# A change to a kernel

A Trainium2 kernel in raw Bass. Each change is traced through the code before it is run; then its result is given, and at the end why.

## The inputs

From the reference program:

~~~python
D_MODEL = 1024
BATCH = 1
SEQ = 1024
DEPTH = 1
DEC_BATCH = 8
DEC_SEQ = 8
PAST_LEN = 4096
PAGE_SIZE = 128
HEAD_DIM = 64
N_ATT_HEADS = 8
ATT_BRANCHES = ((128, 1), (512, 4), (2048, 16))
MAX_WINDOW = 2048
ROPE_THETA = 500000.0
ROPE_DIM = HEAD_DIM // 4
N_RET_HEADS = 4
RET_QK_DIM = 64
RET_V_DIM = 128
RET_THETA = 10000.0
RET_CHUNK = 128
ATT_WIDTH = N_ATT_HEADS * HEAD_DIM
RET_QK_WIDTH = N_RET_HEADS * RET_QK_DIM
RET_V_WIDTH = N_RET_HEADS * RET_V_DIM
MIX_WIDTH = ATT_WIDTH + RET_V_WIDTH
IN_WIDTH = 3 * ATT_WIDTH + 2 * RET_QK_WIDTH + 2 * RET_V_WIDTH
D_FF = 4 * D_MODEL
EPS = 1e-6
kernel_name = 'hybrid_dilated_attn_retention_decode_step'
F32 = jnp.float32
_drawn_inputs = setup_inputs
def setup_inputs(seed: int = 0) -> dict:
    key = jax.random.key(seed)
    ks = jax.random.split(key, 16)
    cache_len = min(MAX_WINDOW, PAST_LEN)
    def nrm(k, shape, s):
        return jax.random.normal(k, shape, F32) * s
    return {
        'x_prompt': nrm(ks[0], (BATCH, SEQ, D_MODEL), 1.0),
        'x_sample': nrm(ks[1], (DEC_BATCH, DEC_SEQ, D_MODEL), 1.0),
        'c_prompt': nrm(ks[2], (BATCH, D_MODEL), 1.0),
        'c_sample': nrm(ks[3], (DEC_BATCH, D_MODEL), 1.0),
        'cache_k': nrm(ks[4], (DEPTH, DEC_BATCH, cache_len, N_ATT_HEADS, HEAD_DIM), 1.0),
        'cache_v': nrm(ks[5], (DEPTH, DEC_BATCH, cache_len, N_ATT_HEADS, HEAD_DIM), 1.0),
        'state_ret': nrm(ks[6], (DEPTH, DEC_BATCH, N_RET_HEADS, RET_QK_DIM, RET_V_DIM), 1.0),
        'w_ada': nrm(ks[7], (DEPTH, D_MODEL, 6 * D_MODEL), 0.5 * D_MODEL ** -0.5),
        'b_ada': nrm(ks[8], (DEPTH, 6 * D_MODEL), 0.02),
        'w_in': nrm(ks[9], (DEPTH, D_MODEL, IN_WIDTH), D_MODEL ** -0.5),
        'ret_gain': 1.0 + nrm(ks[10], (DEPTH, RET_V_WIDTH), 0.02),
        'w_out': nrm(ks[11], (DEPTH, MIX_WIDTH, D_MODEL), MIX_WIDTH ** -0.5),
        'w_ff1': nrm(ks[12], (DEPTH, D_MODEL, D_FF), D_MODEL ** -0.5),
        'w_ff2': nrm(ks[13], (DEPTH, D_FF, D_MODEL), D_FF ** -0.5),
        'w_ada_f': nrm(ks[14], (D_MODEL, 2 * D_MODEL), 0.5 * D_MODEL ** -0.5),
        'b_ada_f': nrm(ks[15], (2 * D_MODEL,), 0.02),
    }
def setup_inputs(seed=0):
    import zlib
    import numpy as np
    out = dict(_drawn_inputs(seed))
    spreads = {}
    factors = {'cache_k': 3.201, 'ret_gain': 8.0}
    for name, (base, spread) in spreads.items():
        noise = np.random.default_rng([zlib.crc32(name.encode()), seed]).standard_normal(out[name].shape)
        drawn = base * np.exp(spread * noise) if base else spread * noise
        out[name] = __import__('jax').numpy.asarray(drawn.astype(out[name].dtype))
    for name, factor in factors.items():
        out[name] = (out[name] * factor).astype(out[name].dtype)
    return out
~~~

## The kernel

This version passes the check below. Parts that the changes do not touch are left out, as marked.

~~~python
import math
from contextlib import ExitStack
import numpy as np
import concourse.bass as bass
from concourse import mybir
F32 = mybir.dt.float32
F32R = mybir.dt.float32r
ALU = mybir.AluOpType
ACT = mybir.ActivationFunctionType
ds = bass.ds
P = 128
D = 1024
KT = D // P
S = 1024
# ... lines 15 to 26 left out
SH_A, SC_A, G_A, SH_F, SC_F, G_F, SH_L, SC_L = range(8)
FIRST_MODS = 2
COLUMNS_OF = {SH_A: 0, SC_A: 1, SH_F: 2, SC_F: 3}
# ... lines 30 to 52 left out
def constants():
    f = np.float32
    c = {"ident": np.eye(P, dtype=f)}
# ... lines 56 to 108 left out
class Stage:
# ... lines 110 to 114 left out
    def sb(self, name, shape, dt=F32):
        return self.ctx.enter_context(self.nc.sbuf_tensor(f"{self.name}_{name}", shape, dt))
# ... lines 117 to 125 left out
def stage_modulation(nc, io, ps, ident, mod_p, x, xs, ss, c_parts):
    st = Stage(nc, "mod")
    CHUNKS = FIRST_MODS * D // CH
    with st.ctx:
# ... lines 130 to 139 left out
        block = st.block()
        @block.sync
        def _(sp):
            sp.dma_start(crow[0:1, :], io["c_prompt"]).then_inc(c_in, 16)
            sp.dma_start(crow[1:NC, :], io["c_sample"]).then_inc(c_in, 16)
            sp.dma_start(ident[:], io["ident"]).then_inc(c_in, 16)
# ... lines 146 to 150 left out
            sp.dma_start(xs[:], io["x_sample"].rearrange("b t d -> (b t) d")).then_inc(x_in[TT], 16)
# ... lines 152 to 159 left out
        def _(pe):
            pe.wait_ge(dve, 4)
            for k in range(KT):
                last = pe.transpose(ps[:, 7, k * 10:k * 10 + NC], srow[:, k * P:(k + 1) * P], ident[0:NC, 0:NC])
# ... lines 164 to 171 left out
            for k in range(FIRST_MODS * KT):
                mm = pe.transpose(ps[:, 6, k * 10:k * 10 + NC], mrow[:, k * P:(k + 1) * P], ident[0:NC, 0:NC])
            mm.then_inc(mod_turned, 1)
        @block.vector
        def _(dve_):
# ... lines 177 to 188 left out
            dve_.memset(ss[:], 0.0).then_inc(squared, 1)
            dve_.wait_ge(squared, 1)
            def squares(t):
# ... lines 192 to 194 left out
                dve_.tensor_tensor_reduce(sq[t % 2][:], x[:, t, :], x[:, t, :], 1.0, 0.0, ALU.mult, ALU.add,
                                          ss[:, 0, t:t + 1]).then_inc(squared, 1)
# ... lines 197 to 205 left out
            steps.done(dve_.tensor_copy(mod_p[:, 0:FIRST_MODS, :],
# ... lines 207 to 209 left out
            dve_.tensor_tensor_reduce(sq[0][0:NS, :], xs[:], xs[:], 1.0, 0.0, ALU.mult, ALU.add,
                                      ss[0:NS, 0, TT:TT + 1]).then_inc(squared, 1)
def load_columns(eng, io, mod_p, vectors, sem):
    for m in vectors:
        eng.dma_start(mod_p[:, COLUMNS_OF[m], :], io["mod"][0, m * D:(m + 1) * D].rearrange("(k p) -> p k", p=P),
# ... lines 215 to 222 left out
def rms_rows(steps, act_ready, root_ready, T, n, nth=1):
    dve, ss, v, r, t = steps.eng, T["ss"], T["v"], T["r"], T["t"]
    steps.wait()
    steps.then(dve.tensor_scalar(v[:, 0:n], ss[:, 0:n], 1.0 / D, EPS, ALU.mult, ALU.add))
# ... lines 227 to 229 left out
    steps.then(dve.tensor_tensor(ss[:, 0:n], r[:, 0:n], r[:, 0:n], ALU.mult))
    steps.then(dve.tensor_tensor(ss[:, 0:n], ss[:, 0:n], v[:, 0:n], ALU.mult))
    steps.then(dve.tensor_scalar(ss[:, 0:n], ss[:, 0:n], -0.5, 1.5, ALU.mult, ALU.add))
    steps.then(dve.tensor_tensor(r[:, 0:n], r[:, 0:n], ss[:, 0:n], ALU.mult))
def norm_part(st, block, io, ps, ident, mod_p, z_hi, z_lo, zs, sh, sc, jsh, jsc, x, xs, ss, scs, shs, zf,
              sp_extra=None, act_extra=None, pool_extra=None):
    T = {n: st.sb(f"norm_{n}", [P, 16]) for n in ("v", "r", "t", "ss")}
    s_in, dve, v_ready, root = (st.sem(n) for n in ("s_in", "dve", "v_ready", "root"))
    r_ready, xn_dve, xn_act, xs_ready, turned, zf_ready, hi_ready, lo_dve, lo_pool = (
        st.sem(n) for n in ("r_ready", "xn_dve", "xn_act", "xs_ready", "turned", "zf_ready", "hi_ready", "lo_dve", "lo_pool"))
# ... lines 240 to 242 left out
    def _(sp):
        if sp_extra:
            sp_extra(sp)
        for dst, m in ((scs, sc), (shs, sh)):
            load_rows(sp, io, None, dst, m, s_in)
    def low_part(eng, u, done):
        h, k = units[u]
        cols = slice(h * CH, (h + 1) * CH)
        eng.wait_ge(hi_ready, u + 1)
        eng.tensor_tensor(z_lo[:, k, cols], zf[u % 4], z_hi[:, k, cols].bitcast(F32), ALU.subtract).then_inc(done, 1)
    @block.scalar
    def _(act):
        act.wait_ge(v_ready, 1)
        act.activation(T["t"][:, 0:9], T["v"][:, 0:9], ACT.Sqrt).then_inc(root, 1)
        act.wait_ge(r_ready, 1)
        for t in range(1, TT, 2):
            act.mul(x[:, t, :], x[:, t, :], T["r"][:, t:t + 1]).then_inc(xn_act, 1)
        if act_extra:
            act_extra(act)
        for u, (h, k) in enumerate(units):
            act.wait_ge(zf_ready, u + 1)
            act.copy(z_hi[:, k, h * CH:(h + 1) * CH], zf[u % 4]).then_inc(hi_ready, 1)
        act.wait_ge(zs_turned, 1)
        act.copy(zs[:, :, 0:NS], ps[:, 7, :].rearrange("p (k n) -> p k n", n=NS)).then_inc(zs_hi, 1)
    @block.gpsimd
    def _(pool):
        if pool_extra:
            pool_extra(pool)
        for u in range(1, len(units), 2):
            low_part(pool, u, lo_pool)
    @block.vector
    def _(dve_):
        steps = Steps(dve_, dve)
        steps.done(dve_.tensor_scalar(mod_p[:, jsc, :], mod_p[:, jsc, :], 1.0, None, ALU.add))
        steps.then(dve_.tensor_tensor(T["ss"][:, 0:9], ss[:, 0, 0:9], ss[:, 1, 0:9], ALU.add))
        rms_rows(steps, v_ready, root, T, 9)
        dve_.sem_inc(r_ready, 1)
        for t in range(0, TT, 2):
            dve_.tensor_scalar(x[:, t, :], x[:, t, :], T["r"][:, t:t + 1], None, ALU.mult).then_inc(xn_dve, 1)
        def sample():
            dve_.wait_ge(s_in, 16 * 16)
            steps.then(dve_.tensor_scalar(scs, scs, 1.0, None, ALU.add))
            steps.then(dve_.scalar_tensor_tensor(out=xs[:], in0=xs[:], scalar=T["r"][0:NS, 8:9], in1=scs,
                                                 op0=ALU.mult, op1=ALU.mult))
            dve_.tensor_tensor(xs[:], xs[:], shs, ALU.add).then_inc(xs_ready, 1)
        for u, (h, k) in enumerate(units):
            dve_.wait_ge(turned, u + 1)
            if u >= 4 and u % 2:
                dve_.wait_ge(lo_pool, u // 2 - 1)
            elif u >= 4:
                dve_.wait_ge(lo_dve, u // 2 - 1)
            dve_.tensor_scalar(zf[u % 4], ps[:, u % 6, :], mod_p[:, jsc, k:k + 1], mod_p[:, jsh, k:k + 1],
                               ALU.mult, ALU.add).then_inc(zf_ready, 1)
            if u == KT:
                sample()
            if u % 2:
                low_part(dve_, u - 1, lo_dve)
        dve_.wait_ge(zs_hi, 1)
        dve_.tensor_tensor(zs[:, :, NS:P], ps[:, 7, :].rearrange("p (k n) -> p k n", n=NS),
                           zs[:, :, 0:NS].bitcast(F32), ALU.subtract).then_inc(zf_ready, 1)
    @block.tensor
    def _(pe):
        for u, (h, k) in enumerate(units):
            pe.wait_ge(xn_dve, 2 * (h + 1))
            pe.wait_ge(xn_act, 2 * (h + 1))
            if u >= 6:
                pe.wait_ge(zf_ready, u - 5)
            for j in range(4):
                mm = pe.transpose(ps[:, u % 6, j * P:(j + 1) * P], x[:, 4 * h + j, k * P:(k + 1) * P], ident[:])
            mm.then_inc(turned, 1)
        pe.wait_ge(xs_ready, 1)
        for k in range(KT):
            mm = pe.transpose(ps[:, 7, k * NS:(k + 1) * NS], xs[:, k * P:(k + 1) * P], ident[0:NS, 0:NS])
# ... lines 316 to 321 stand in the diff
        eng.wait_ge(sem, count)
def stage_projection(nc, io, ps, ident, mod_p, z_hi, z_lo, zs, x, xs_room, ss, c_parts):
    st = Stage(nc, "inp")
    w_dram, out = io["w_in"], io["proj"]
    NCH = IN_W // CH
    OUTS = TT + 1
    BANKS, ROWS = 6, 2
    QUARTERS = 4
    quarter = lambda q: slice(q * KT // QUARTERS, (q + 1) * KT // QUARTERS)
    ADA = (6 - FIRST_MODS) * D // AW_CH
    PIECES = ADA + 2 * D // AW_CH
    PER = PIECES // NCH
    assert PIECES == NCH * PER and 2 * PER == TT
    with st.ctx:
        raw = [x[:, s * TT // 2:(s + 1) * TT // 2, :].rearrange("p t (a c) -> p (t a) c", c=CH) for s in range(2)]
        w_hi = [st.sb(f"whi{s}", [P, KT, CH], F32R) for s in range(2)]
        w_lo = [st.sb(f"wlo{s}", [P, KT, CH], F32R) for s in range(2)]
        row = [st.sb(f"row{s}", [P, CH]) for s in range(ROWS)]
        room = st.sb("room", [P, 2 * KT * AW_CH])
        a_hi, a_lo = (st.sb(n, [P, KT, AW_CH], F32R) for n in ("a_hi", "a_lo"))
        a_raw = [room[:, s * KT * AW_CH:(s + 1) * KT * AW_CH].rearrange("p (k c) -> p k c", k=KT) for s in range(2)]
        a_row = [xs_room[0:NC, s * AW_CH:(s + 1) * AW_CH] for s in range(2)]
        a_low = [xs_room[0:NC, (2 + s) * AW_CH:(3 + s) * AW_CH] for s in range(2)]
        raw_in = [[st.sem(f"raw_in{s}_{q}") for q in range(QUARTERS)] for s in range(2)]
        raw_free, w_free, w_hi_done, made, bank_free, a_hi_done, a_ready, a_made, a_low_done, added, a_sum = (
            st.sem(n) for n in ("raw_free", "w_free", "w_hi_done", "made", "bank_free", "a_hi_done", "a_ready", "a_made",
                                "a_low_done", "added", "a_sum"))
        row_free = [st.sem(f"row_free{s}") for s in range(ROWS)]
        a_in, stored = ([st.sem(f"{n}{s}") for s in range(2)] for n in ("a_in", "stored"))
        wv = w_dram.rearrange("o (k p) n -> p (o k) n", p=P)
        ada = io["w_ada"].rearrange("o (k p) n -> p (o k) n", p=P)
        ada_f = io["w_ada_f"].rearrange("(k p) n -> p k n", p=P)
        xs = xs_room[0:NS, :]
# ... lines 355 to 362 stand in the diff
                eng.dma_start(raw[s][:, quarter(q), :],
                              wv[:, quarter(q), ds(i * 2 * CH + s * CH, CH)]).then_inc(raw_in[s][q], 16)
        @block.sync
        def _(sp):
            def load(s, w, b, col):
                sp.dma_start(a_raw[s], w[:, :, ds(col, AW_CH)]).then_inc(a_in[s], 16)
                sp.dma_start(a_row[s], b[ds(col, AW_CH)].partition_broadcast(NC)).then_inc(a_in[s], 16)
            def store(t, s, col):
                sp.wait_ge(a_sum, t + 1)
                sp.dma_start(io["mod"][:, ds(col, AW_CH)], a_row[s]).then_inc(stored[s], 16)
            first, last = FIRST_MODS * D, 6 * D
            sp.sem_inc(raw_free, 2 * QUARTERS)
            wait_all(sp, half_read)
            load_weights(sp, 0, 0)
            wait_all(sp, x_read)
            load_weights(sp, 0, 1)
            wait_all(sp, z_ready)
            load(0, ada_f, io["b_ada_f"], 0)
            load(1, ada_f, io["b_ada_f"], AW_CH)
            for t in range(2):
                store(t, t, last + t * AW_CH)
                sp.wait_ge(stored[t], 16)
                load(t, ada, io["b_ada"][0], first + t * AW_CH)
            with sp.Fori(1, ADA // 2) as i:
                for s in range(2):
                    to, fro = sp.snap(i * 2 * AW_CH + (first + (s - 2) * AW_CH)), sp.snap(i * 2 * AW_CH + (first + s * AW_CH))
                    store(2 * i + s, s, to)
                    sp.wait_ge(stored[s], 16 * i + 16)
                    load(s, ada, io["b_ada"][0], fro)
            for t in range(ADA, PIECES):
                s = t % 2
                store(t, s, first + (t - 2) * AW_CH if t < ADA + 2 else last + (t - ADA) * AW_CH)
                sp.wait_ge(stored[s], 16 * (t // 2) + 16)
                if t + 2 < PIECES:
                    load(s, ada_f, io["b_ada_f"], (t + 2 - ADA) * AW_CH)
        @block.vector
        def _(dve):
            def split(i, s):
                dve.wait_ge(w_free, 2 * i + s + 1)
                for q in range(QUARTERS):
                    k = quarter(q)
                    dve.wait_ge(raw_in[s][q], 16 * i + 16)
                    dve.tensor_copy(w_hi[s][:, k, :], raw[s][:, k, :]).then_inc(w_hi_done, 1)
                    dve.wait_ge(w_hi_done, QUARTERS * (2 * i + s) + q + 1)
                    dve.tensor_tensor(w_lo[s][:, k, :], raw[s][:, k, :], w_hi[s][:, k, :].bitcast(F32),
                                      ALU.subtract).then_inc(raw_free, 1)
            def pieces(i, s):
                for j in range(PER):
                    t = PER * (2 * i + s) + j
                    dve.wait_ge(a_low_done, t + 1)
                    dve.tensor_tensor(a_row[j % 2], ps[0:NC, 6 + j % 2, 0:AW_CH], a_row[j % 2], ALU.add).then_inc(added, 1)
                    dve.wait_ge(added, t + 3)
                    dve.tensor_tensor(a_row[j % 2], a_row[j % 2], a_low[j % 2], ALU.add).then_inc(a_sum, 1)
            dve.sem_inc(added, 2)
            split(0, 0)
            with dve.Fori(0, NCH // 2 - 1) as i:
                split(i, 1)
                pieces(i, 0)
                split(i + 1, 0)
                pieces(i, 1)
            split(NCH // 2 - 1, 1)
            pieces(NCH // 2 - 1, 0)
            pieces(NCH // 2 - 1, 1)
        @block.gpsimd
        def _(pool):
            with pool.Fori(0, PIECES // 2) as i:
                for s in range(2):
                    pool.wait_ge(a_hi_done, 2 * i + s + 1)
                    pool.tensor_tensor(a_lo[:], a_raw[s], a_hi[:].bitcast(F32), ALU.subtract).then_inc(a_ready, 1)
        @block.tensor
        def _(pe):
            pe.sem_inc(w_free, 2)
            wait_all(pe, z_ready)
            with pe.Fori(0, NCH // 2) as i:
                for s in range(2):
                    for o in range(OUTS):
# ... lines 439 to 441 left out
                        if o < TT:
                            parts = ((z_hi, w_hi), (z_hi, w_lo), (z_lo, w_hi))
                            cols = slice(o * P, (o + 1) * P)
                        else:
                            parts = ((zs, w_hi), (zs, w_lo))
# ... lines 447 to 467 left out
        def _(act):
# ... lines 469 to 489 left out
            wait_all(act, z_ready)
# ... lines 491 to 501 left out
def banks(ps, first, n):
    return ps[:, first:first + n, :].rearrange("p b c -> p (b c)")
def stage_prompt_attention(nc, io, ps, ident, mix_hi, mix_lo):
    st = Stage(nc, "att", clear=True)
    UNITS = 2 * TT
    HALF = HD // 8
    with st.ctx:
# ... lines 509 to 534 left out
        block = st.block()
# ... lines 536 to 568 left out
        def _(pe):
# ... lines 570 to 572 left out
            with pe.Fori(0, 2) as i:
                for s in range(2):
# ... lines 575 to 586 left out
                    def turn(u):
                        pe.wait_ge(prob_done, base + u + 1)
                        for k in range(unit(u)[1] + 1):
                            mm = pe.transpose(banks(ps, 4, 2)[:, k * P:(k + 1) * P], prob[u % 3][:, k * P:(k + 1) * P], ident[:])
# ... lines 591 to 598 left out
                    def turn_heads(s, part):
                        pe.wait_ge(roped, 6 * (2 * i + s) + 6)
                        for t in range(TT):
                            mm = pe.transpose(banks(ps, 2 * part, 2)[:, t * P:(t + 1) * P], qk[s][:, part * TT + t, :], ident[:])
# ... lines 603 to 741 left out
def stage_prompt_retention(nc, io, ps, ident, mix_hi, mix_lo):
    st = Stage(nc, "ret")
    W2 = 2 * RV
    with st.ctx:
# ... lines 746 to 781 left out
        block = st.block()
# ... lines 783 to 922 left out
        def _(pe):
            def turn(src, first, sem):
                for t in range(TT):
                    mm = pe.transpose(banks(ps, first, 2)[:, t * P:(t + 1) * P], src(t), ident[:])
# ... lines 927 to 992 left out
def stage_sample_heads(nc, io, ps, ident, mix_s, q_blocks, kT_new, K, k_in):
    st = Stage(nc, "smp", clear=True)
    QC, VC, GC = 3 * AW, 3 * AW + 2 * RH * RD, 3 * AW + 2 * RH * RD + RH * RV
    with st.ctx:
# ... lines 997 to 1023 left out
        block = st.block()
# ... lines 1025 to 1114 left out
        def _(pe):
            pe.wait_ge(roped, 1)
            for c in range(8):
                mm = pe.transpose(ps[:, 0, c * NS:(c + 1) * NS], x[:, c * P:(c + 1) * P], ident[0:NS, 0:NS])
            mm.then_inc(att_turned, 1)
            pe.wait_ge(rotated, 1)
            for c in range(2 * RH):
                mm = pe.transpose(ps[:, 1, c * NS:(c + 1) * NS], twice[:, c].rearrange("p a d -> p (a d)"), ident[0:NS, 0:NS])
# ... lines 1123 to 1141 left out
            for h in range(RH):
                mm = pe.transpose(ps[:, 2, h * NS:(h + 1) * NS], on[:, h * RV:(h + 1) * RV], ident[0:NS, 0:NS])
            mm.then_inc(o_turned, 1)
def stage_sample_attention(nc, io, ps, ident, mix_s, q_blocks, kT_new, K, k_in):
    st = Stage(nc, "cache")
    CHUNKS = ((0, 4), (4, 4), (8, 2))
    PAIRS = DB // 2
    with st.ctx:
# ... lines 1150 to 1167 left out
        block = st.block()
        @block.sync
        def _(sp):
# ... lines 1171 to 1173 left out
            def values(i, b, first=False):
                if not first:
# ... lines 1176 to 1179 left out
            values(0, 0, first=True)
            values(0, 1, first=True)
# ... lines 1182 to 1191 left out
        def _(pe):
            def turn(i, n):
                b, (first, count) = n // 3, CHUNKS[n % 3]
                if n % 3 == 0:
                    pe.wait_ge(k_in[b], 16 * 7 * i + 16 * 7)
                for c in range(4):
                    for t in range(count):
                        mm = pe.transpose(ps[:, c, t * P:(t + 1) * P], K[b][:, first + t, c * P:(c + 1) * P], ident[:])
                mm.then_inc(turned, 1)
            def scores(i, n):
                b, (first, count) = n // 3, CHUNKS[n % 3]
# ... lines 1203 to 1212 left out
            def turn_probs(j):
                pe.wait_ge(exp_done, j + 1)
                for t in range(KTILES + 1):
                    w = P if t < KTILES else DS
                    out = ps[:, t // 4, (t % 4) * P:(t % 4 + 1) * P] if t < KTILES else ps[0:DS, 3, 0:P]
                    mm = pe.transpose(out, prob[:, t * P:t * P + w], ident[:])
# ... lines 1219 to 1233 left out
            def turn_rows(j):
                pe.wait_ge(rows_done, j + 1)
                for c in range(4):
                    mm = pe.transpose(ps[:, 7, c * P:(c + 1) * P], rows[:, c * P:(c + 1) * P], ident[:])
                mm.then_inc(rows_turned, 1)
            def pair(i, first=False):
                j = i - 1
                turn(i, 0)
                for n in range(6):
                    pe.wait_ge(kT_act, 6 * i + n + 1)
                    pe.wait_ge(kT_dve, 6 * i + n + 1)
                    if n == 0 and not first:
# ... lines 1246 to 1253 left out
                    if n in (1, 2) and not first:
                        values(j, n - 1)
                    if n == 4 and not first:
                        turn_rows(j)
            pair(0, first=True)
# ... lines 1259 to 1272 left out
        def _(act):
# ... lines 1274 to 1285 left out
            def pair(i, first=False):
                j = i - 1
                if not first:
# ... lines 1289 to 1291 left out
                for n in range(6):
# ... lines 1293 to 1295 left out
                    if n == 0 and not first:
                        take_probs(j)
                if not first:
                    take_rows(j)
            pair(0, first=True)
# ... lines 1301 to 1309 left out
        def _(dve):
# ... lines 1311 to 1334 left out
            def pair(i, first=False):
                j = i - 1
                if not first:
                    softmax_top(j)
                for n in range(6):
# ... lines 1340 to 1347 left out
                    if n == 0 and not first:
                        take_probs(j)
                    if n == 3 and not first:
                        scale_rows(j)
                if not first:
                    take_rows(j)
            pair(0, first=True)
# ... lines 1355 to 1362 left out
def stage_output(nc, io, ps, mod_p, mix_hi, mix_lo, mix_s, x, xs, ss):
    st = Stage(nc, "outp", clear=True)
# ... lines 1365 to 1367 left out
    with st.ctx:
# ... lines 1369 to 1380 left out
        block = st.block()
        @block.sync
        def _(sp):
# ... lines 1384 to 1391 left out
            load_columns(sp, io, mod_p, (SH_F, SC_F), columns_in)
            for t in range(TT):
                sp.dma_start(x[:, t, :], io["x_prompt"][0, t * P:(t + 1) * P, :]).then_inc(x_in[t], 16)
            sp.dma_start(xs[:], io["x_sample"].rearrange("b t d -> (b t) d")).then_inc(x_in[TT], 16)
# ... lines 1396 to 1400 left out
            sp.dma_start(io["x1"][S:S + NS, :], xs[:]).then_inc(put, 16)
# ... lines 1402 to 1404 left out
        def _(pool):
            pool.memset(ss[:], 0.0).then_inc(zeroed, 1)
            for c in range(NCH):
                for o in range(OUTS):
                    n = c * OUTS + o
                    dst = x[:, o, c * CH:(c + 1) * CH] if o < TT else xs[:, c * CH:(c + 1) * CH]
# ... lines 1411 to 1415 left out
        def _(act):
# ... lines 1417 to 1421 left out
            for c in range(NCH):
                for o in range(OUTS):
# ... lines 1424 to 1429 left out
                    dst = x[:, o, c * CH:(c + 1) * CH] if o < TT else xs[:, c * CH:(c + 1) * CH]
# ... lines 1431 to 1434 left out
                    act.activation(sq[rows, :], dst, ACT.Square, accum_out=ss[rows, c, o:o + 1]).then_inc(squared, 1)
# ... lines 1436 to 1455 left out
                        dve.tensor_tensor(row[n % 2][0:NS, :], ps[0:NS, n % BANKS, :], sq[0:NS, :], ALU.add).then_inc(sum_done, 1)
                        dve.wait_ge(sum_done, c + 1)
                        dve.tensor_tensor(row[n % 2][0:NS, :], row[n % 2][0:NS, :], gate_s[:, cols], ALU.mult).then_inc(gated, 1)
        @block.tensor
        def _(pe):
            for c in range(NCH):
                for o in range(OUTS):
                    n = c * OUTS + o
                    bank = ps[:, n % BANKS, :]
                    if n >= BANKS:
                        pe.wait_ge(gated, n - BANKS + 1)
                    if o < TT:
                        parts = ((mix_hi, w_hi), (mix_hi, w_lo), (mix_lo, w_hi))
                        cols = slice(o * P, (o + 1) * P)
                    else:
                        parts = ((mix_s, w_hi), (mix_s, w_lo))
                        cols = slice(0, P)
                    for k in range(KT):
                        if o == 0 and k % (KT // QUARTERS) == 0:
                            pe.wait_ge(w_lo_done, QUARTERS * c + k // (KT // QUARTERS) + 1)
                        for a, (z, w) in enumerate(parts):
                            mm = pe.matmul(bank, z[:, k, cols], w[c][:, k, :], start=(k == 0 and a == 0),
                                           stop=(k == KT - 1 and a == len(parts) - 1))
                    mm.then_inc(made, 1)
def stage_mlp(nc, io, ps, ident, mod_p, z_hi, z_lo, zs, y, ys, ss, last_rows, last_ss):
    st = Stage(nc, "mlp")
    J = GF // P
    turned_s = lambda ps: ps[:, 4, GF:GF + J * P].rearrange("p (j n) -> p j n", n=P)[:, :, 0:NS]
    MAIN = 2 * J
    OUTS = 2 * (TT + 1)
    with st.ctx:
        w1_raw, w2_raw = st.sb("w1_raw", [P, KT, GF]), st.sb("w2_raw", [P, J, D])
        w1_hi, w1_lo = (st.sb(n, [P, KT, GF], F32R) for n in ("w1_hi", "w1_lo"))
        w2_hi, w2_lo = (st.sb(n, [P, J, D], F32R) for n in ("w2_hi", "w2_lo"))
        h_hi, h_lo = ([st.sb(f"{n}{s}", [P, J, S], F32R) for s in range(2)] for n in ("h_hi", "h_lo"))
        hs = [st.sb(f"hs{s}", [P, J, P], F32R) for s in range(2)]
        pos = [st.sb(f"pos{s}", [P, CH]) for s in range(2)]
        lo_part, hid_s = st.sb("lo_part", [NS, GF]), st.sb("hid_s", [P, GF])
        (w1_in, w2_in, w1_free, w2_free, w1_hi_done, w2_hi_done, w1_ready, w2_ready, made1, relu_done, sq_done, h_hi_done,
         h_ready, s_made, s_lo, s_sum, hid_done, s_turned, hs_hi, hs_ready, made2, added, h_free, zeroed) = (st.sem(n) for n in (
            "w1_in", "w2_in", "w1_free", "w2_free", "w1_hi_done", "w2_hi_done", "w1_ready", "w2_ready", "made1", "relu_done",
            "sq_done", "h_hi_done", "h_ready", "s_made", "s_lo", "s_sum", "hid_done", "s_turned", "hs_hi", "hs_ready",
            "made2", "added", "h_free", "zeroed"))
        last_w2 = [w[:].rearrange("p k c -> p (k c)").rearrange("p (j n) -> p j n", j=J) for w in (w1_hi, w1_lo)]
        rows_in, ss_zeroed, gated, summed, squared = (st.sem(n) for n in ("rows_in", "ss_zeroed", "gated", "summed", "squared"))
        x1_in = [st.sem(f"x1_in{s}") for s in range(2)]
        x1_room = w1_raw[:].rearrange("p k c -> p (k c)").rearrange("p (s d) -> p s d", s=2)
        w1v = io["w_ff1"].rearrange("o (k p) n -> p (o k) n", p=P)
        w2v = io["w_ff2"].rearrange("o (j p) n -> p (o j) n", p=P)
        block = st.block()
        def split_hi(act, hi, raw, raw_in, free, hi_done, g):
            act.wait_ge(raw_in, 16 * g + 16)
            act.wait_ge(free, g + 1)
            act.copy(hi[:], raw[:]).then_inc(hi_done, 1)
        def split_lo(pool, lo, raw, hi, hi_done, ready, g):
            pool.wait_ge(hi_done, g + 1)
            pool.tensor_tensor(lo, raw[:], hi.bitcast(F32), ALU.subtract).then_inc(ready, 1)
        def load_w1(sp, g):
            sp.wait_ge(w1_ready, g + 1)
            sp.dma_start(w1_raw[:], w1v[:, :, ds(g * GF, GF)]).then_inc(w1_in, 16)
        def load_w2(sp, g):
            sp.wait_ge(w2_ready, g + 1)
            sp.dma_start(w2_raw[:], w2v[:, ds(g * J, J), :]).then_inc(w2_in, 16)
        def sp_first(sp):
            sp.sem_inc(w1_free, 1)
            sp.sem_inc(w2_free, 1)
            sp.sem_inc(w1_ready, 1)
            sp.sem_inc(w2_ready, 1)
            load_w1(sp, 0)
            load_w2(sp, 0)
# ... lines 1526 to 1532 stand in the diff
            act_extra=lambda act: split_hi(act, w1_hi, w1_raw, w1_in, w1_free, w1_hi_done, 0))
        @block.sync
        def _(sp):
            wait_all(sp, z_ready)
            for dst, m in zip(last_rows, (G_F, SC_L, SH_L)):
                load_rows(sp, io, dst, None, m, rows_in)
            with sp.Fori(1, NG) as g:
                load_w1(sp, g)
                load_w2(sp, g)
            sp.wait_ge(w1_ready, NG + 1)
            for t in range(TT):
                if t >= 2:
                    sp.wait_ge(summed, t - 1)
                sp.dma_start(x1_room[:, t % 2, :], io["x1"][t * P:(t + 1) * P, :]).then_inc(x1_in[t % 2], 16)
        @block.gpsimd
        def _(pool):
            wait_all(pool, x_read)
            pool.memset(y[:], 0.0).then_inc(zeroed, 1)
            pool.memset(ys[:], 0.0).then_inc(zeroed, 1)
            pool.memset(hid_s[:], 0.0).then_inc(zeroed, 1)
            def square(g, s, u):
                j, half = divmod(u, 2)
                pool.wait_ge(relu_done, MAIN * g + u + 1)
                x = pos[u % 2][:]
                pool.tensor_tensor(x, x, x, ALU.mult).then_inc(sq_done, 1)
            def group(g, s, last=False):
                for u in range(MAIN):
                    square(g, s, u)
                if not last:
                    split_lo(pool, w1_lo[:], w1_raw, w1_hi[:], w1_hi_done, w1_ready, g + 1)
                hi, lo = last_w2 if last else (w2_hi[:], w2_lo[:])
                split_lo(pool, lo, w2_raw, hi, w2_hi_done, w2_ready, g)
            with pool.Fori(0, NG // 2 - 1) as i:
                for s in range(2):
                    group(2 * i + s, s)
            group(NG - 2, 0)
            group(NG - 1, 1, last=True)
            pool.wait_ge(rows_in, 16 * len(last_rows))
            for t in range(TT):
                pool.wait_ge(added, OUTS * (NG - 1) + 2 * t + 2 + 3)
                pool.tensor_tensor(y[:, t, :], y[:, t, :], last_rows[0][:], ALU.mult).then_inc(gated, 1)
        @block.scalar
        def _(act):
            def hidden(g, s, u):
                j, half = divmod(u, 2)
                act.wait_ge(sq_done, MAIN * g + u + 1)
                act.copy(h_hi[s][:, j, half * CH:(half + 1) * CH], pos[u % 2][:]).then_inc(h_hi_done, 1)
            def group(g, s, last=False):
                for u in range(MAIN):
                    act.wait_ge(made1, MAIN * g + u + 1)
                    act.wait_ge(h_ready, MAIN * g + u + 1)
                    act.activation(pos[u % 2][:], ps[:, u, :], ACT.Relu).then_inc(relu_done, 1)
                    if u == 0:
                        act.wait_ge(h_free, g + 1)
                    if u:
                        hidden(g, s, u - 1)
                hidden(g, s, MAIN - 1)
                act.wait_ge(s_made, g + 1)
                act.copy(lo_part[:], ps[NS:P, 4, 0:GF]).then_inc(s_lo, 1)
                if not last:
                    split_hi(act, w1_hi, w1_raw, w1_in, w1_free, w1_hi_done, g + 1)
                else:
                    act.wait_ge(w2_in, 16 * g + 16)
                    act.wait_ge(w1_free, g + 2)
                    act.copy(last_w2[0], w2_raw[:]).then_inc(w2_hi_done, 1)
                act.wait_ge(s_turned, g + 1)
                act.copy(hs[s][:, :, 0:NS], turned_s(ps)).then_inc(hs_hi, 1)
                if not last:
                    split_hi(act, w2_hi, w2_raw, w2_in, w2_free, w2_hi_done, g)
            with act.Fori(0, NG // 2 - 1) as i:
                for s in range(2):
                    group(2 * i + s, s)
            group(NG - 2, 0)
            group(NG - 1, 1, last=True)
            act.wait_ge(w2_ready, NG + 1)
            act.wait_ge(ss_zeroed, 1)
            sq = w2_raw[:, 0, :]
            for t in range(TT):
                act.wait_ge(summed, t + 1)
                if t:
                    act.wait_ge(squared, t)
                act.activation(sq, y[:, t, :], ACT.Square, accum_out=last_ss[:, t:t + 1]).then_inc(squared, 1)
        @block.vector
        def _(dve):
            dve.sem_inc(h_ready, 2)
            dve.sem_inc(added, 3)
            dve.sem_inc(hs_ready, 1)
            dve.wait_ge(zeroed, 3)
            dve.memset(last_ss[:], 1.0).then_inc(ss_zeroed, 1)
            def hidden(g, s):
                for u in range(MAIN):
                    j, half = divmod(u, 2)
                    cols = slice(half * CH, (half + 1) * CH)
                    dve.wait_ge(h_hi_done, MAIN * g + u + 1)
                    dve.tensor_tensor(h_lo[s][:, j, cols], pos[u % 2][:], h_hi[s][:, j, cols].bitcast(F32),
                                      ALU.subtract).then_inc(h_ready, 1)
                dve.wait_ge(s_lo, g + 1)
                dve.tensor_tensor(hid_s[0:NS, :], ps[0:NS, 4, 0:GF], lo_part[:], ALU.add).then_inc(s_sum, 1)
                dve.wait_ge(s_sum, g + 1)
                dve.scalar_tensor_tensor(out=hid_s[0:NS, :], in0=hid_s[0:NS, :], scalar=0.0, in1=hid_s[0:NS, :], op0=ALU.max,
                                         op1=ALU.mult).then_inc(hid_done, 1)
            def hidden_sample(g, s):
                dve.wait_ge(hs_hi, g + 1)
                dve.tensor_tensor(hs[s][:, :, NS:P], turned_s(ps),
                                  hs[s][:, :, 0:NS].bitcast(F32), ALU.subtract).then_inc(hs_ready, 1)
            def residual(t):
                dve.wait_ge(gated, t + 1)
                dve.wait_ge(x1_in[t % 2], 16 * (t // 2) + 16)
                dve.tensor_tensor(y[:, t, :], y[:, t, :], x1_room[:, t % 2, :], ALU.add).then_inc(summed, 1)
            def add(g, last=False):
                for o in range(OUTS):
                    t, c = divmod(o, 2)
                    cols = slice(c * CH, (c + 1) * CH)
                    dst = y[:, t, cols] if t < TT else ys[:, cols]
                    dve.wait_ge(made2, OUTS * g + o + 1)
                    dve.tensor_tensor(dst, dst, ps[:, 5 + o % 3, :], ALU.add).then_inc(added, 1)
                    if last and o >= 5 and o % 2:
                        residual(o // 2 - 2)
                dve.wait_ge(added, OUTS * g + OUTS + 3)
            hidden(0, 0)
            hidden_sample(0, 0)
            with dve.Fori(0, NG // 2 - 1) as i:
                for s in range(2):
                    g = 2 * i + s
                    hidden(g + 1, 1 - s)
                    add(g)
                    hidden_sample(g + 1, 1 - s)
            hidden(NG - 1, 1)
            add(NG - 2)
            hidden_sample(NG - 1, 1)
            add(NG - 1, last=True)
            residual(TT - 1)
# ... lines 1665 to 1674 stand in the diff
                        for a, (w, z) in enumerate(((w1_hi, z_hi), (w1_hi, z_lo), (w1_lo, z_hi))):
                            mm = pe.matmul(ps[:, u, :], w[:, k, j * P:(j + 1) * P], z[:, k, rows],
                                           start=(k == 0 and a == 0), stop=(k == KT - 1 and a == 2))
                    mm.then_inc(made1, 1)
                pe.wait_ge(hs_ready, g + 1)
                for k in range(KT):
                    for a, w in enumerate((w1_hi, w1_lo)):
                        mm = pe.matmul(ps[:, 4, 0:GF], zs[:, k, :], w[:, k, :], start=(k == 0 and a == 0),
                                       stop=(k == KT - 1 and a == 1))
                mm.then_inc(s_made, 1)
                pe.wait_ge(s_made, g + 1)
                pe.sem_inc(w1_free, 1)
            def turn_sample(g, s):
                pe.wait_ge(hid_done, g + 1)
                for j in range(J):
                    mm = pe.transpose(ps[:, 4, GF + j * P:GF + (j + 1) * P], hid_s[:, j * P:(j + 1) * P], ident[:])
                mm.then_inc(s_turned, 1)
            def second(g, s, last=False):
                hi, lo = last_w2 if last else (w2_hi[:], w2_lo[:])
                pe.wait_ge(w2_ready, g + 2)
                pe.wait_ge(h_ready, MAIN * g + MAIN + 2)
                for o in range(OUTS):
                    t, c = divmod(o, 2)
                    cols = slice(c * CH, (c + 1) * CH)
                    out = ps[:, 5 + o % 3, :]
                    pe.wait_ge(added, OUTS * g + o + 1)
                    if t < TT:
                        parts = [(h[s][:, j, t * P:(t + 1) * P], w[:, j, cols]) for j in range(J)
                                 for h, w in ((h_hi, hi), (h_hi, lo), (h_lo, hi))]
                    else:
                        if c == 0:
                            pe.wait_ge(hs_ready, g + 2)
                        parts = [(hs[s][:, j, :], w[:, j, cols]) for j in range(J) for w in (hi, lo)]
                    for a, (h, w) in enumerate(parts):
                        mm = pe.matmul(out, h, w, start=(a == 0), stop=(a == len(parts) - 1))
                    mm.then_inc(made2, 1)
# ... lines 1711 to 1717 stand in the diff
                    g = 2 * i + s
                    first(g + 1, 1 - s)
                    second(g, s)
                    turn_sample(g + 1, 1 - s)
            first(NG - 1, 1)
            second(NG - 2, 0)
            turn_sample(NG - 1, 1)
            second(NG - 1, 1, last=True)
def stage_last(nc, io, y, ys, last_rows, ss):
    st = Stage(nc, "last")
    _, sc, sh = last_rows
    with st.ctx:
        x1s, y_lo, sq = (st.sb(n, [NS, D]) for n in ("x1s", "y_lo", "sq"))
        gate_s, sc_s, sh_s = (st.sb(n, [NS, D]) for n in ("gate_s", "sc_s", "sh_s"))
        T = {n: st.sb(n, [P, 16]) for n in ("v", "r", "t")}
        T["ss"] = ss
        T_s = {n: st.sb(f"{n}_s", [P, 1]) for n in ("ss", "v", "r", "t")}
        x_in, m_in, dve_s, v_ready, root, scaled, done, put, sample_done, lo_done, summed, ss_ready, squared = (
            st.sem(n) for n in ("x_in", "m_in", "dve_steps", "v_ready", "root", "scaled", "done", "put", "sample_done",
                                "lo_done", "summed", "ss_ready", "squared"))
        y_out = io["y_prompt"][0].rearrange("(t p) d -> p t d", p=P)
        block = st.block()
        @block.sync
        def _(sp):
            sp.dma_start(x1s[:], io["x1"][S:, :]).then_inc(x_in, 16)
            for s, m in ((gate_s, G_F), (sc_s, SC_L), (sh_s, SH_L)):
                load_rows(sp, io, None, s, m, m_in)
            for t in range(TT):
                sp.wait_ge(done, t + 1)
                sp.dma_start(y_out[:, t, :], y[:, t, :]).then_inc(put, 16)
            sp.wait_ge(sample_done, 1)
            sp.dma_start(io["y_sample"].rearrange("b t d -> (b t) d"), x1s[:]).then_inc(put, 16)
            sp.wait_ge(put, 16 * (TT + 1))
        @block.scalar
        def _(act):
            act.wait_ge(v_ready, 1)
            act.activation(T["t"][:, 0:TT], T["v"][:, 0:TT], ACT.Sqrt).then_inc(root, 1)
            act.copy(y_lo[:], ys[NS:P, :]).then_inc(lo_done, 1)
            act.wait_ge(summed, 3)
            act.wait_ge(ss_ready, 1)
            act.activation(sq[:], x1s[:], ACT.Square, accum_out=T_s["ss"][0:NS, 0:1]).then_inc(squared, 1)
            act.wait_ge(v_ready, 2)
            act.activation(T_s["t"][:], T_s["v"][:], ACT.Sqrt).then_inc(root, 1)
        @block.gpsimd
        def _(pool):
            pool.wait_ge(lo_done, 1)
            pool.tensor_tensor(y_lo[:], y_lo[:], ys[0:NS, :], ALU.add).then_inc(summed, 1)
            pool.wait_ge(m_in, 16 * 3 * DB)
            pool.wait_ge(summed, 1)
            pool.tensor_tensor(y_lo[:], y_lo[:], gate_s[:], ALU.mult).then_inc(summed, 1)
            pool.wait_ge(x_in, 16)
            pool.wait_ge(summed, 2)
            pool.tensor_tensor(x1s[:], x1s[:], y_lo[:], ALU.add).then_inc(summed, 1)
        @block.vector
        def _(dve):
            steps = Steps(dve, dve_s)
            dve.memset(T_s["ss"][:], 1.0).then_inc(ss_ready, 1)
            steps.done(dve.tensor_scalar(sc[:], sc[:], 1.0, None, ALU.add))
            rms_rows(steps, v_ready, root, T, TT)
            for t in range(TT):
                dve.scalar_tensor_tensor(out=y[:, t, :], in0=y[:, t, :], scalar=T["r"][:, t:t + 1], in1=sc[:],
                                         op0=ALU.mult, op1=ALU.mult).then_inc(scaled, 1)
                dve.wait_ge(scaled, t + 1)
                dve.tensor_tensor(y[:, t, :], y[:, t, :], sh[:], ALU.add).then_inc(done, 1)
                if t == TT - 2:
                    dve.wait_ge(m_in, 16 * 3 * DB)
                    steps.done(dve.tensor_scalar(sc_s[:], sc_s[:], 1.0, None, ALU.add))
                    dve.wait_ge(squared, 1)
                    rms_rows(steps, v_ready, root, T_s, 1, 2)
            steps.then(dve.scalar_tensor_tensor(out=x1s[:], in0=x1s[:], scalar=T_s["r"][0:NS, 0:1], in1=sc_s[:],
                                                op0=ALU.mult, op1=ALU.mult))
            dve.tensor_tensor(x1s[:], x1s[:], sh_s[:], ALU.add).then_inc(sample_done, 1)
def program(nc, io):
    Stage.used.clear()
    with ExitStack() as ctx:
        held = lambda c, n, shape, dt=F32: c.enter_context(nc.sbuf_tensor(n, shape, dt))
        ps = ctx.enter_context(nc.psum_tensor("ps", [P, 8, CH], F32))
        ident, mod_p = held(ctx, "ident", [P, P]), held(ctx, "mod_p", [P, 4, KT])
# ... lines 1796 to 1798 left out
        with ExitStack() as c:
            x, xs, ss = row_parts(c, "x")
            c_parts = held(c, "c_parts", [P, KT, NS], F32R)
            stage_modulation(nc, io, ps, ident, mod_p, x, xs[0:NS, :], ss, c_parts)
            z_hi, z_lo, zs = feature_parts(c, "z")
            stage_projection(nc, io, ps, ident, mod_p, z_hi, z_lo, zs, x, xs, ss, c_parts)
        with ExitStack() as c:
            mix_hi, mix_lo, mix_s = feature_parts(c, "mix")
            stage_prompt_attention(nc, io, ps, ident, mix_hi, mix_lo)
            stage_prompt_retention(nc, io, ps, ident, mix_hi, mix_lo)
            with ExitStack() as cc:
# ... lines 1810 to 1812 left out
                stage_sample_heads(nc, io, ps, ident, mix_s, q_blocks, kT_new, K, k_in)
                stage_sample_attention(nc, io, ps, ident, mix_s, q_blocks, kT_new, K, k_in)
            x, xs, ss = row_parts(c, "res")
            stage_output(nc, io, ps, mod_p, mix_hi, mix_lo, mix_s, x, xs[0:NS, :], ss)
            last_rows = [held(c, n, [P, D]) for n in ("gate_row", "scale_row", "shift_row")]
            last_ss = held(c, "last_ss", [P, 16])
            stage_mlp(nc, io, ps, ident, mod_p, mix_hi, mix_lo, mix_s, x, xs, ss, last_rows, last_ss)
            stage_last(nc, io, x, xs, last_rows, last_ss)
# ... lines 1821 to 1826 left out
    io = {n: nc.dram_tensor(f"in_{n}", s, F32, kind="ExternalInput").ap() for n, s in shapes.items()}
    for n, s in _OUTS:
        io[n] = nc.dram_tensor(f"out_{n}", s, F32, kind="ExternalOutput").ap()
# ... lines 1830 to 1842 left out
~~~

## The check

Each version is built for the chip and then run in the instruction-level simulator with its race detector on. The run must end, and the outputs must be finite and agree with the reference within bounds. A version can fail by a data race, a semaphore race, a deadlock, NaN or inf, wrong values, a read of memory that it has not written, or a refusal by the build. The simulator fills memory that was never written with NaN and refuses most reads of bytes that still belong to an earlier tile. The race detector takes semaphore waits and drains, with what follows from them, as order. Queue order serves between TensorE's matmuls and transposes, except in the row-tile case below; on another engine it does not order a compute instruction's write after an earlier compute instruction's read, whatever the distance. It also counts as data races, when nothing orders them, two engines on one PSUM bank and 32-partition quadrant, reads included; two matmuls from different row tiles of one tiling mode into one bank and quadrant; and two Pool instructions in which different Q7 cores both read or both write the same 16 partitions, the cores being counted from each operand's start partition. A wait on an engine's compute instruction covers its earlier compute instructions. Most reads of SBUF or PSUM bytes last written under another tensor's name are refused, padding included.

## Change 1, to the kernel above

~~~diff
--- before.py
+++ after.py
@@ -316,6 +316,7 @@
         mm.then_inc(zs_turned, 1)
     n = len(units)
     return ([(hi_ready, n), (lo_dve, n // 2), (lo_pool, n // 2), (zs_hi, 1), (zf_ready, n + 1)],
+            [(hi_ready, n // 2), (lo_dve, n // 4), (lo_pool, n // 4), (zf_ready, n - 3)],
             [(turned, n // 2)], [(turned, n), (zs_turned, 1)])
 def wait_all(eng, waits):
     for sem, count in waits:
@@ -355,8 +356,8 @@
         scs, shs = room[0:NS, 0:D], room[0:NS, D:2 * D]
         zf = [room[:, 2 * D + u * CH:2 * D + (u + 1) * CH] for u in range(4)]
         block = st.block()
-        z_ready, half_read, x_read = norm_part(st, block, io, ps, ident, mod_p, z_hi, z_lo, zs, SH_A, SC_A, 0, 1, x, xs, ss,
-                                               scs, shs, zf)
+        z_ready, _, half_read, x_read = norm_part(st, block, io, ps, ident, mod_p, z_hi, z_lo, zs, SH_A, SC_A, 0, 1, x, xs, ss,
+                                                  scs, shs, zf)
         def load_weights(eng, i, s):
             eng.wait_ge(raw_free, QUARTERS * (2 * i + s) + QUARTERS)
             for q in range(QUARTERS):
@@ -1526,7 +1527,7 @@
         def pool_first(pool):
             split_lo(pool, w1_lo[:], w1_raw, w1_hi[:], w1_hi_done, w1_ready, 0)
         zf = [last_rows[2][:, 0:CH], last_rows[2][:, CH:2 * CH], pos[0][:], pos[1][:]]
-        z_ready, _, x_read = norm_part(
+        z_ready, z_half, _, x_read = norm_part(
             st, block, io, ps, ident, mod_p, z_hi, z_lo, zs, SH_F, SC_F, 2, 3, y, ys[0:NS, :], ss,
             last_rows[0][0:NS, :], last_rows[1][0:NS, :], zf,
             sp_extra=sp_first, pool_extra=pool_first,
@@ -1665,10 +1666,12 @@
         @block.tensor
         def _(pe):
             pe.sem_inc(h_free, 2)
-            wait_all(pe, z_ready)
-            def first(g, s):
+            wait_all(pe, z_half)
+            def first(g, s, opening=False):
                 pe.wait_ge(w1_ready, g + 2)
                 for u in range(MAIN):
+                    if opening and u == 1:
+                        wait_all(pe, z_ready)
                     j, half = divmod(u, 2)
                     rows = slice(half * CH, (half + 1) * CH)
                     for k in range(KT):
@@ -1711,7 +1714,7 @@
                 pe.wait_ge(made2, OUTS * g + OUTS)
                 pe.sem_inc(w2_free, 1)
                 pe.sem_inc(h_free, 1)
-            first(0, 0)
+            first(0, 0, opening=True)
             turn_sample(0, 0)
             with pe.Fori(0, NG // 2 - 1) as i:
                 for s in range(2):
~~~

### Trace

1. Hunks in the diff's order.
 - `norm_part` returns a fourth list, placed second: `(hi_ready, n // 2), (lo_dve, n // 4), (lo_pool, n // 4), (zf_ready, n - 3)`.
 - `stage_projection` unpacks four values and drops the new one.
 - `stage_mlp` unpacks four and names the new one `z_half`.
 - On the tensor engine, `wait_all(pe, z_ready)` becomes `wait_all(pe, z_half)`. `first` gains `opening`, and z_ready is waited for at u == 1.
 - The first call passes `opening=True`.
 - Reached: PSUM bank 0, z_hi/z_lo columns 0:512, made1, and whatever relied on made1 implying z_ready.

2. Unpacking. The return order is full, half, `[(turned, n // 2)]`, `[(turned, n), (zs_turned, 1)]`. The projection takes `z_ready, _, half_read, x_read` and the MLP takes `z_ready, z_half, _, x_read`. Each name still holds its earlier list, so both calls agree with the return.

3. Values of n. The line defining `units` is left out. The printed code uses `(h, k)` pairs, `if u == KT: sample()`, and waits of `2 * (h + 1)` on four row tiles. That fits 2 halves of KT = 8, so n = 16 with h outermost. z_half is then hi_ready 8, lo_dve 4, lo_pool 4, zf_ready 13.

4. Is z complete for the opening matmuls? For u = 0, `j, half = divmod(0, 2)` gives rows 0:512 and j = 0. Units 0 to 7 write these columns for k = 0 to 7.
 - ACT writes z_hi in order, so hi_ready 8 covers all eight.
 - DVE does low_part 0, 2, 4, 6 (lo_dve 4) and Pool does 1, 3, 5, 7 (lo_pool 4).
 - The later units write columns 512:1024, which are disjoint bytes.

 Every z operand of u = 0 is therefore written and ordered.

5. Is bank 0 free? Norm transposes use `ps[:, u % 6, ...]`, so bank 0 holds units 0, 6 and 12. Unit 12's DVE read increments zf_ready to 13, exactly the count waited for. DVE may still be reading bank 1 (unit 13), 2 (14), 3 (15) or 7 (the zs subtraction), but none of these is bank 0. The matmul with `start` clears only its own bank's bits, as the Trainium skill's PSUM page states. u = 1 opens bank 1 after z_ready, which includes zf_ready 17. The banks hold.

6. Are the weights ready? `pe.wait_ge(w1_ready, g + 2)` asks for 2: one from SP's `sem_inc(w1_ready, 1)` and one from Pool's split_lo in `pool_first`. split_lo itself waited for w1_hi_done. Neither depends on made1, so no cycle arises. The sample transposes precede u = 0 on the PE queue as before, and z_ready needs nothing from u = 0. ACT reaches made1 only after its norm copies. No deadlock.

7. Who now runs earlier because of made1? ACT in `group(0, 0)` waits for made1 1 and h_ready 1, then does `act.activation(pos[u % 2][:], ps[:, u, :], ACT.Relu)`, writing pos[0]. The MLP's zf list is `[last_rows[2][:, 0:CH], last_rows[2][:, CH:2 * CH], pos[0][:], pos[1][:]]`, so pos[0] is zf[2]. Its units are 2, 6, 10 and 14.

 The question is whether unit 14's readers of zf[2] are finished when the Relu writes it. There are two: ACT's copy to z_hi, and DVE's `low_part(dve_, u - 1, lo_dve)` run at u = 15, which raises lo_dve to 8.

8. Before the change, made1 1 implied z_ready: hi_ready 16, lo_dve 8, lo_pool 8, zf_ready 17. Both readers were covered. Now `z_half` stands ahead of made1 1, with lo_dve 4 and zf_ready 13. DVE's tensor_scalar for unit 13 comes before low_part(12), which comes before low_part(14), so the new counts do not reach it.

9. Other roads to DVE's low_part(14):
 - ACT's wait `zf_ready, u + 1` at u = 15 is for 16, made by DVE's tensor_scalar of unit 15. That instruction is issued before low_part(14), so it does not cover it.
 - ACT's `zs_turned` comes from PE transposes needing xs_ready, which DVE raises in `sample()` at u = 8. Too early.
 - `h_ready` 1 comes from `dve.sem_inc(h_ready, 2)`, issued after low_part(14), after `dve_.wait_ge(zs_hi, 1)` and after the zs subtraction. No DVE wait on lo_dve 8 or zf_ready 17 stands between. The PSUM page warns that an increment by a sequencer-only instruction is no completion signal for earlier engine work: earlier instructions need only be dispatched. The kernel elsewhere waits first, as in `pe.wait_ge(s_made, g + 1)` before `pe.sem_inc(w1_free, 1)`.
 - zs_hi comes from ACT itself and says nothing of DVE.

 No printed wait orders ACT's write of pos[0] after DVE's read.

10. ACT's own copy of unit 14 also reads zf[2], and queue order does not serve on ACT. Here h_ready does help: DVE passed `eng.wait_ge(hi_ready, u + 1)`, that is 15, before reaching the sem_inc, and ACT waits for h_ready. A passed wait is carried along, so this pair is ordered. DVE's write of zf[2] for unit 14 is covered by zf_ready 15. The unordered pair left for the Relu write is with the low_part(14) read.

11. pos[1] is zf[3], with last unit 15 read by Pool's low_part. ACT writes it only after made1 2, and PE raises that after `wait_all(pe, z_ready)` at u = 1, which has lo_pool 8. Pool's square of pos[0] follows relu_done. The y memset waits for x_read, and SP's row loads into last_rows wait for z_ready themselves. The pos[1] write, the y memset and SP's row loads did not move; Pool's square moves with the Relu.

12. Forecast. The bank and z accesses of the early matmuls look sound: counts 8, 4, 4 and 13 match their purposes. The flaw lies one engine further on. The Relu for u = 0 overwrites pos[0] while DVE's subtraction for unit 14 may still read it as zf[2], because made1 no longer carries lo_dve 8. In time the 24 matmuls probably leave DVE finished, so values would likely be right; a detector working from waits should still report the pair. The one doubt is whether the simulator credits the bare `dve.sem_inc(h_ready, 2)` as covering earlier DVE work. A data race is expected first.

Verdict before the run: it fails with a data race (chance of passing: 24 in 100).

### Result

The version failed with a data race.

~~~text
RaceCondition: Single-core race (core 0)
WRITE(mlp_pos0) without proper synchronization with prior op READ(mlp_pos0) which is DVE instruction #940, but this WRITE is only synchronized with DVE instructions through #939.
Prior Instruction I-6298 : DVE TensorTensor wait:S[mlp_hi_ready]>=15 out=[dt.float32r@mix_lo_set+6656:[[8192, 128], [1, 512]]] in=[dt.float32@mlp_pos0_set:[[512, 128], [1, 512]], dt.float32@mix_hi_set+6656:[[8192, 128], [1, 512]]] op=AluOpType.subtract  update:S[mlp_lo_dve]++1
Current Instruction I-6586 : ACT Activation wait:S[mlp_h_ready]>=R[Activation_tmp_6582] out=[dt.float32@mlp_pos0_set:[[512, 128], [1, 512]]] in=[dt.float32@ps_set:[[4096, 128], [1, 512]], 0, 1, 0] func=ActivationFunctionType.Relu  update:S[mlp_relu_done]++1
~~~

## Trying a fix

Steps 7 to 9 found it. The prior READ, DVE #940, waits for hi_ready 15, so it is `low_part` of unit 14 on zf[2]. I-6586 is the Relu writing pos[0]. DVE #939 is unit 15's tensor_scalar, covered by zf_ready 16. ACT lacks lo_dve 8.

~~~diff
--- before.py
+++ after.py
@@ -1575,4 +1575,5 @@
         @block.scalar
         def _(act):
+            wait_all(act, z_ready)
             def hidden(g, s, u):
                 j, half = divmod(u, 2)
~~~

ACT now waits for lo_dve 8 before any Relu, which orders DVE #940 and, through hi_ready 16, ACT's own copies ahead of the write. PE keeps its early start on `z_half`. Nothing behind the five z_ready counts needs the MLP part of ACT, so no cycle appears, and all are final values. A second fault hidden by the first is the remaining risk, but bank 0 and the z columns were recounted and look covered. Chance of passing: 92 in 100.

The patched version passed the check.

The run confirms that ACT's wait closes the reported race and leaves no second fault that the check reports; the patched version was not run on a chip. It cures the fault. The list orders more than `lo_dve` 8, the count the reported pair lacked, and gives up the first Relu's overlap with the rest of the norm's work. PE's early start stays. The wait could also stand on DVE, before `dve.sem_inc(h_ready, 2)`, untested there.

## Why change 1 failed

The deciding rule comes from the Trainium skill's PSUM page: an increment by a sequencer-only instruction follows the dispatch of earlier engine instructions, not their completion. Before the change, PE's `wait_all(pe, z_ready)` stood ahead of the first `made1` and protected the Relu. On a chip nothing printed enforces the order either, so the hazard is real; whether the delay of 24 matmuls would hide it was not run.

The trace in hindsight. The forecast was right, and steps 7 to 9 decided it. The failing run settles the doubt in step 12: the bare increment does not cover the DVE read. Step 10's ordering of ACT's own copy fits the message, which names only DVE's read, though that pair is not shown separately. Step 3 rested on the left-out `units` line; the message's wait for `mlp_hi_ready` 15 and the offset 6656 (6 × 1024 + 512, so k = 6, second half) agree with n = 16 and unit 14.

To carry over. When a wait on one engine is weakened to start it earlier, list every engine that relied on its completion semaphore for bytes other engines still use, under whatever name, and check that the remaining waits cover the completion of those uses. A bare `sem_inc` signals that completion only behind a wait for it or an explicit drain.
